# A change to a kernel

A Trainium2 kernel in raw Bass. Each change is traced through the code before it is run; then its result is given, and at the end why.

## The inputs

From the reference program:

~~~python
D_MODEL = 1024
BATCH = 1
SEQ = 512
DEPTH = 2
GRID_W = 64
CTX_LEN = 256
QBLK = 128
ROPE_THETA = 10000.0
EPS = 1e-6
POOL_GROUPS = 4
POOL_CH = 64
POOL_DIM = POOL_GROUPS * POOL_CH
POOL_WINDOWS = (2, 4, 8, 16)
HEAD_DIM = 64
GQA_HEADS = 12
GQA_KV_HEADS = 4
GQA_GROUP = GQA_HEADS // GQA_KV_HEADS
GQA_Q_DIM = GQA_HEADS * HEAD_DIM
GQA_KV_DIM = GQA_KV_HEADS * HEAD_DIM
L0_IN = POOL_DIM + GQA_Q_DIM + 2 * GQA_KV_DIM
L0_MIX = POOL_DIM + GQA_Q_DIM
MLA_HEADS = 8
MLA_NOPE = 64
MLA_ROPE = 32
MLA_QK = MLA_NOPE + MLA_ROPE
MLA_V = 64
MLA_Q_LORA = 384
MLA_KV_LORA = 256
NA_HEADS = 8
NA_HEAD_DIM = 64
NA_DIM = NA_HEADS * NA_HEAD_DIM
NA_ROWS = 8
NA_COLS = 16
L1_IN = MLA_Q_LORA + MLA_KV_LORA + MLA_ROPE + 3 * NA_DIM
L1_MIX = MLA_HEADS * MLA_V + NA_DIM
FFN_DIM = -(-8 * D_MODEL // (3 * 256)) * 256
DEPTH_2 = 1
N_HEADS = D_MODEL // HEAD_DIM
N_MOBA = N_HEADS // 4
N_FOX = (N_HEADS - N_MOBA) // 2
N_DIL = N_HEADS - N_MOBA - N_FOX
N_ALIBI = N_MOBA + N_DIL
def setup_inputs(seed=0):
    out = dict(first_inputs(seed))
    for name, value in second_inputs(seed + 1).items():
        if name != "x":
            out[name + "_2"] = value
    return out
def setup_inputs(seed=0):
    import zlib
    import numpy as np
    out = dict(_drawn_inputs(seed))
    spreads = {}
    factors = {'l0_norm_mix': 3.039,
     'l0_pool_scale': 3.076,
     'l0_q_gain': 8.0,
     'l0_k_gain': 8.0,
     'l1_norm_mix': 6.691,
     'l1_mla_q_a_gain': 8.0,
     'l1_mla_kv_a_gain': 4.081,
     'l1_mla_q_gain': 8.0,
     'l1_mla_k_gain': 8.0,
     'l1_na_q_gain': 8.0,
     'l1_na_k_gain': 8.0,
     'l1_na_rpb': 8.0,
     'attn_norm_2': 2.983,
     'q_gain_2': 6.324,
     'k_gain_2': 6.273,
     'out_gain_2': 37.494,
     'mlp_norm_2': 10.606}
    for name, (base, spread) in spreads.items():
        noise = np.random.default_rng([zlib.crc32(name.encode()), seed]).standard_normal(out[name].shape)
        drawn = base * np.exp(spread * noise) if base else spread * noise
        out[name] = jnp.asarray(drawn.astype(out[name].dtype))
    for name, factor in factors.items():
        out[name] = (out[name] * factor).astype(out[name].dtype)
    return out
~~~

## The kernel

This version passes the check below. Parts that the changes do not touch are left out, as marked.

~~~python
from contextlib import ExitStack
import numpy as np
import concourse.bass as bass
from concourse import mybir
ALU = mybir.AluOpType
ACT = mybir.ActivationFunctionType
F32 = mybir.dt.float32
F32R = mybir.dt.float32r
AX_X = mybir.AxisListType.X
P = 128
D = 1024
KD = D // P
TX, TC = 512, 256
T = TX + TC
# ... lines 15 to 31 left out
X_CTX = ((0, TX), (TX, TC))
# ... lines 33 to 35 left out
    mats = np.zeros((P, 7, P), np.float32)
# ... lines 37 to 56 left out
    rope = np.stack([np.cos(a0), np.sin(a0)], 1).astype(np.float32)
# ... lines 58 to 90 left out
def build(nc, A, out):
    with ExitStack() as ctx:
# ... lines 93 to 101 left out
        xT = sb("xT", [P, KD, T])
# ... lines 103 to 105 left out
        scr = sb("scr", [P, 8, T])
        sq, qr, tmp, rsb = (scr[:, 2 * i:2 * i + 2] for i in range(4))
        ssq = sb("ssq", [P, T])
        rt = sb("rt", [P, 2, TX])
        vreg = sb("vreg", [P, 2 * T])
        rope = sb("rope", [P, 2, TX])
        mats = sb("mats", [P, 6, P])
        qmask = sb("qmask", [12, 6])
        vrow = sb("vrow", [P, 2, P])
        vcol = sb("vcol", [P, 2, P])
        mod = sb("mod", [P, 2, 48, 2])
        amix = sb("amix", [P, 4, KD, 2])
# ... lines 118 to 120 left out
        poolw = sb("poolw", [P, 2, P])
        eps = sb("eps", [P, 1])
# ... lines 123 to 125 left out
        stat = sb("stat", [P, 4, 80])
        ss12 = sb("ss12", [P, 2, 3, 4])
        G = [ctx.enter_context(nc.psum_tensor(f"G{i}", [P, 1024], F32)) for i in range(4)]
        pad_dram = nc.dram_tensor("rpb_padded", (NAH * 15, 47), F32, kind="Internal").ap()
        hhi = big_a[:, 0:KD * T].rearrange("p (k t) -> p k t", k=KD)
        hlo = big_a[:, KD * T:].rearrange("p (k t) -> p k t", k=KD)
        ahi = big_b[:, 0:KD * T].rearrange("p (k t) -> p k t", k=KD)
        alo = big_b[:, KD * T:].rearrange("p (k t) -> p k t", k=KD)
        af, bf = plain_a[:], plain_b[:]
        def part(base, at, *dims):
            n = int(np.prod(dims))
            v = base[:, at:at + n]
            if len(dims) == 1:
                return v
            return v.rearrange("p (a b) -> p a b", a=dims[0])
        ident, ones_d, blk64, ones_q, ones_kv, rot64 = (mats[:, i, :] for i in range(6))
        halves = vrow[:, 0, :]
        q0T, k0T = part(bf, 0, 6, T), part(bf, 6 * T, 2, T)
        PB = 8 * T
        UPW = 8 + TX + 8 + 8 + TC + 8
        upad, ptmp = part(bf, PB, 2, UPW), part(bf, PB + 2 * UPW, 2, UPW)
# ... lines 147 to 179 left out
        rsm3 = rope[0:8, 1, :].rearrange("p (a b) -> p a b", a=4)
        sqg = [ssq[:, 0:TX], arow[:, 0, :]]
        nrm3 = part(bf, 4096, KD, TX)
        fhi = big_b[:, 0:4096].rearrange("p (k t) -> p k t", k=KD)
        flo = big_b[:, 4096:8192].rearrange("p (k t) -> p k t", k=KD)
# ... lines 185 to 191 stand in the diff
            def __init__(self, tiles):
                self.tiles = tiles
            def __getitem__(self, at):
# ... lines 195 to 221 left out
        gfree = [sem(f"gfree{i}") for i in range(4)]
        plan = {}
# ... lines 224 to 233 left out
        def plan_unit(key, split=True, n_dmas=1, r=None):
# ... lines 235 to 243 left out
        def plan_aux(key, group=None):
            if group is None:
                group = cnt["g"]
                cnt["g"] += 1
            plan[key] = (cnt["a"], group)
            cnt["a"] += 1
            return group
        def plan_ada(l, i):
            for q in range(4):
                plan_unit(("ada", l, i, q), split=False)
                if q:
# ... lines 255 to 267 stand in the diff
        def plan_inputs(st, units, vts, sums, two=(), ada=()):
            seq = []
            open_group = None
# ... lines 271 to 293 left out
        def item(s, dst, gain, n, mat, rope=False, raw_at=None, start=True, stop=True, members=None, parts=None):
# ... lines 295 to 297 left out
        at = 0
        for name, n in (("c", 8), ("c_ctx", 8), ("an2", 8), ("mn2", 8), ("pscale", 2), ("qa", 3), ("kva", 2),
                        ("og2", 8), ("q2", 8), ("k2", 8), ("q0", 1), ("k0", 1), ("nq", 1), ("nk", 1),
                        ("mq", 1), ("mk", 1)):
            VC[name] = at
            at += n
# ... lines 304 to 310 stand in the diff
        for i in range(2):
            S0[i] = item(i, k0T[:, i], vc("k0"), T, blk64, rope=True)
        for t, n in enumerate(L0_Q):
# ... lines 314 to 320 stand in the diff
        plan_aux(("pool", 0))
        plan_aux(("pool", 1))
        def plan_square(key, ada=()):
# ... lines 324 to 356 left out
        LAT_Q, LAT = 4, 10
# ... lines 358 to 489 left out
        FOX_TILES = [2, 3, 4]
        GROUPS3 = [(0, 3, 384), (3, 6, 384), (6, 8, 256)]
        FOX_AT = [0, 128, 384, 768]
# ... lines 493 to 536 left out
            if 3 <= n < PA3.n + 3:
                PA3.take(("pv", n - 3))
        PH = {}
# ... lines 540 to 546 stand in the diff
        stage_sems("in2", "fg", "cum")
        stage_sems("latent", "hi", "lo")
        stage_sems("lat", "wkv", "cos", "gain", "table", "krsq", "step", "square", "ss", "std", "tok", "vcopy")
        stage_sems("att2", "rpb0", "rpb1", "mask", "table")
        stage_sems("fin", "x", "copy", "out")
        BASE = {}
        def shared_sems(names, stages):
            for i, name in enumerate(names):
                s = sem(name)
                total = 0
                for st, counts in stages:
                    PH[st, name.split("_")[-1]] = s
                    BASE[st, name.split("_")[-1]] = total
                    total += counts[i]
# ... lines 561 to 565 left out
        shared_sems(("in_vcopy", "in_vdone", "in_square", "in_std", "in_normed", "in_rotated"),
                    [("in0", input_counts(S0, L0_V)), ("in1", input_counts(S1, range(4))),
                     ("in2", input_counts(S2, range(8)))])
        shared_sems(("pair_scores", "pair_max", "pair_prob", "pair_turned", "pair_pta", "pair_ptd", "pair_pv", "pair_ofree",
                     "pair_rs", "pair_rst", "pair_rsm", "pair_rb", "pair_nrm", "pair_hi", "pair_lo"),
                    [(C.st, (C.n, 2 * C.n, 2 * C.n, len(C.by), C.n_act, C.n_dve, C.n, len(C.use), C.tiles, C.tiles, C.tiles)
# ... lines 572 to 578 stand in the diff
        def when(what, count):
            return PH[what], count + BASE.get(what, 0)
        def product_of(key, j=0):
# ... lines 582 to 585 left out
        def auxiliary(key):
            return aux_done, plan[key][0] + 1
        def group_of(key):
            return plan[key][-1]
        def release(ins, key):
            return ins.then_inc(gfree[group_of(key) % 4], 1)
        def free(eng, key):
            eng.sem_inc(gfree[group_of(key) % 4], 1)
        def ps(key, n=T, rows=P):
            return G[group_of(key) % 4][0:rows, 0:n]
        block = ctx.enter_context(nc.Block())
        @block.sync
        def _(sp):
# ... lines 599 to 605 left out
            with nc.allow_non_contiguous_dma(reason="small vectors"):
# ... lines 607 to 611 left out
                for key, src in (("c", two("c", P)), ("c_ctx", rows_of("c_ctx"))):
                    sp.dma_start(vrow[VC[key]:VC[key] + KD, 1, :], src).then_inc(PH["set", "cond"], 16)
                for q in range(RING):
                    load_ada(0, 0, q)
                sp.dma_start(mats[:, 1:6], A["mats"][:, 1:6]).then_inc(PH["set", "mats"], 16)
# ... lines 617 to 623 left out
                    ins = sp.dma_start(raw[:, r % RING, 0:rows, at:at + width], src)
                    ins.then_inc(landed[r % RING], 16)
                    at += width
# ... lines 627 to 633 stand in the diff
                for n in range(len(cols)):
                    if n == 0 or n > len(ada_groups):
                        load(plan[st, "U", n][1], [(w[:, :, c:c + m], m) for c, m in cols[n]])
                    if n < len(ada_groups):
                        load(plan[st, "U", n + 1][1], [(w[:, :, c:c + m], m) for c, m in cols[n + 1]])
                        ada(*ada_groups[n])
# ... lines 640 to 651 left out
            def paired_rows(m):
                r = plan["wout", 0, m][1]
                cols = slice(P * m, P * m + P)
# ... lines 655 to 728 left out
            pool.tensor_copy(zpad[0:NAH * 15, 8:39], zrow[0:NAH * 15, ::-1]).then_inc(PH["set", "pad"], 1)
# ... lines 730 to 778 left out
            def link(ins):
                step[0] += 1
                ins.then_inc(PH["att3", "slope"], 1)
                pool.wait_ge(PH["att3", "slope"], step[0])
# ... lines 783 to 892 left out
        def _(act):
            n_split = cnt["u"]
            def upper(u, j=0):
                r = unit_ring[u]
                act.wait_ge(landed[r % RING], ring_total[r] + 16 * j)
                if u >= 2:
                    act.wait_ge(unit_done, u - 1 + 4 * j)
                act.activation(whi[:, u % 2], raw[:, r % RING], ACT.Copy).then_inc(hi_done, 1)
            chain = [0]
            def link(ins):
                chain[0] += 1
                ins.then_inc(act_step, 1)
                act.wait_ge(act_step, chain[0])
            def root_table():
                act.activation(spare[:], eps[:], ACT.Sqrt)
            def ada(l, i):
                act.wait_ge(*product_of(("ada", l, i, 3)))
                turn = i + 12 * l
                if turn >= 2:
                    act.wait_ge(*auxiliary(("adaT", (turn - 2) // 12, (turn - 2) % 12)))
                key = ("ada", l, i, 3)
                release(act.activation(arow[:, turn % 2, :], G[group_of(key) % 4][:, 0:512], ACT.Copy), key)
            def residual_square(i, m, n):
                act.wait_ge(*when((f"res{i}", "x"), m + 1))
                if m >= 2:
                    act.wait_ge(*when((f"res{i}", "ssq"), m - 1))
                act.activation(sq[:, m % 2, 0:n], xT[:, m, 0:n], ACT.Square).then_inc(PH[f"res{i}", "sq"], 1)
            def norm(i, ranges, shift):
                n = sum(r[1] for r in ranges)
                act.wait_ge(*auxiliary(("norm", i)))
                release(act.activation(rsb[:, 1, 0:n // P], ps(("norm", i), n // P), ACT.Sqrt, bias=eps[:, 0:1]),
                        ("norm", i))
                act.wait_ge(gfree[group_of(("norm", i)) % 4], group_of(("norm", i)) // 4 + 1)
                act.sem_inc(PH[f"norm{i}", "std"], 1)
                for k in range(KD):
                    act.wait_ge(*when((f"norm{i}", "tmp"), k + 1))
                    for q, (t0, w) in enumerate(ranges):
                        ins = act.activation(hhi[:, k, t0:t0 + w], tmp[:, k % 2, t0:t0 + w], ACT.Identity,
                                             bias=shift(k, q))
                    ins.then_inc(PH[f"norm{i}", "hi"], 1)
            def inputs(st, sums, vts, n_units, other, prefetch=True, ada_groups=()):
                vs = sorted(vts)
                done_std = 0
                for n in range(n_units + 1):
                    if n < n_units:
# ... lines 938 to 954 left out
                        if n in sums:
# ... lines 956 to 962 left out
                            order = it["parts"] or whole
# ... lines 964 to 968 left out
                            for out_at, (src_at,) in order(sq[:, s % 2, 0:w], (ps(key, w),)):
                                ins = act.activation(out_at, src_at, ACT.Square)
                            ins.then_inc(PH[st, "square"], 1)
                            act.wait_ge(*when((st, "square"), s + 1))
                            free(act, key)
                        if n in other:
# ... lines 975 to 981 stand in the diff
                        w = it["n"]
                        act.wait_ge(*auxiliary(key))
                        if done_std >= 2:
                            act.wait_ge(*when((st, "normed"), done_std - 1))
                        root = act.activation(rsb[:, done_std % 2, 0:w], ps(key, w), ACT.Sqrt, bias=eps[:, 0:1])
                        root.then_inc(PH[st, "std"], 1)
# ... lines 988 to 1002 left out
            def exponentials(C, n):
                if n >= C.n:
                    return
                for h in range(2):
# ... lines 1007 to 1009 left out
                    act.activation(p, p, ACT.Exp, bias=stat[:, 0, c:c + 1], scale=-1.0,
                                   accum_out=stat[:, 1, c:c + 1]).then_inc(PH[C.st, "prob"], 1)
# ... lines 1012 to 1148 left out
                                               sq[:, b // 2:b // 2 + 1, 0:n], ACT.Copy).then_inc(PH[sems, "hi"], 1)
# ... lines 1150 to 1162 left out
                                           sq[:, b % 2:b % 2 + 1, 0:n], ACT.Copy).then_inc(PH[sems, "hi"], 1)
# ... lines 1164 to 1183 left out
            act.dma_start(xtok[:, 0:4, :], A["x"].rearrange("a (t p) d -> p (a t) d", p=P)).then_inc(PH["set", "xload"], 16)
            act.dma_start(xtok[:, 4:6, :], A["ctx"].rearrange("a (t p) d -> p (a t) d", p=P)).then_inc(PH["set", "xload"], 16)
            act.wait_ge(*auxiliary("cond"))
            act.wait_ge(*when(("set", "cszero"), 1))
            act.activation(cs[:, :, 0], ps("cond")[:, 0:KD], ACT.Silu)
            act.activation(cs[:, :, 1], ps("cond")[:, KD:2 * KD], ACT.Silu).then_inc(PH["set", "silu"], 1)
            act.wait_ge(PH["set", "silu"], 1)
            free(act, "cond")
            with nc.allow_non_contiguous_dma(reason="small vectors"):
# ... lines 1193 to 1199 stand in the diff
                    act.dma_start(vrow[at:at + n, 0, :], rows_of(name)).then_inc(PH["set", "rows"], 16)
                    at += n
                for key, src in (("an2", two("attn_norm_2", P)),
# ... lines 1203 to 1209 left out
                for key, name in (("q0", "l0_q_gain"), ("k0", "l0_k_gain"), ("nq", "l1_na_q_gain"), ("nk", "l1_na_k_gain")):
                    for i in range(2):
                        act.dma_start(vrow[VC[key]:VC[key] + 1, 1, HD * i:HD * i + HD],
                                     A[name].rearrange("(a p) -> a p", a=1)).then_inc(PH["set", "rows"], 16)
# ... lines 1214 to 1236 stand in the diff
                    act.activation(upad[:, i, 8:8 + TX], g[:, 0:TX], ACT.Copy)
                    ins = act.activation(upad[:, i, 24 + TX:24 + T], g[:, TX:T], ACT.Copy)
                    release(ins, key)
                return f
            inputs("in0", S0, L0_V, 12, {n: pool_tile(i) for i, n in enumerate(L0_POOL)}, ada_groups=ADA_IN0)
            for i in range(2):
                key = ("pool", i)
                act.wait_ge(*auxiliary(key))
                act.activation(hhi[:, i, :], ps(key), ACT.Copy, scale=vc("pscale", i)).then_inc(PH["in0", "pooly"], 1)
# ... lines 1246 to 1300 left out
        def _(pe):
            def take_group(g):
                if g >= 4:
                    pe.wait_ge(gfree[g % 4], g // 4)
            def unit(key, rhi, rlo, ranges, k_tiles=KD, j=0, h_ready=None):
                u, r, g = plan[key]
                pe.wait_ge(raw_free[r % RING], r // RING + 1 + j)
                if g >= 4:
                    pe.wait_ge(gfree[g % 4], g // 4 + j)
                for k in range(k_tiles):
                    if h_ready is not None:
                        pe.wait_ge(*when(h_ready[:2], k + 1 + (h_ready[2] if len(h_ready) > 2 else 0)))
                    for t0, w in ranges:
                        o = G[g % 4][:, t0:t0 + w]
                        pe.matmul(o, whi[:, u % 2, k], rlo[:, k, t0:t0 + w], start=k == 0, stop=False)
# ... lines 1316 to 1322 stand in the diff
                    take_group(g)
                for at, k in enumerate(order):
                    if at >= after:
                        pe.wait_ge(*when(h_ready, at - after + 1))
                    for i, key in enumerate(keys):
                        u, _, g = plan[key]
                        for t0, w in ranges_of(i):
                            o = G[g % 4][:, t0:t0 + w]
                            pe.matmul(o, whi[:, u % 2, k], rhs[1][:, k, t0:t0 + w], start=at == 0, stop=False)
                            pe.matmul(o, wlo[:, u % 2, k], rhs[0][:, k, t0:t0 + w], start=False, stop=False)
# ... lines 1333 to 1338 stand in the diff
                for q in range(4):
                    r = plan["ada", l, i, q][1]
                    pe.wait_ge(landed[r % RING], ring_total[r])
                    w = raw[:, r % RING].rearrange("p (a b) c -> p a (b c)", a=2)
                    for k in range(2):
                        cg = 2 * (q % 2) + k
                        mm = pe.matmul(G[g % 4][32 * cg:32 * cg + 32, 0:512], cs[:, 2 * q + k, :], w[:, k],
                                       start=q < 2, stop=q >= 2)
                    mm.then_inc(raw_free[r % RING], 1)
            def ada_turn(l, i):
                a, g = plan["adaT", l, i]
                turn = i + 12 * l
                key = ("ada", l, i, 3)
                pe.wait_ge(gfree[group_of(key) % 4], group_of(key) // 4 + 1)
                pe.wait_ge(*when(("set", "adasel"), 1))
                take_group(g)
                for b in range(4):
                    mm = pe.matmul(G[g % 4][:, 2 * b:2 * b + 2], arow[:, turn % 2, P * b:P * b + P], adasel[:],
                                   start=True, stop=True)
                aux(mm)
            def latent_rows():
# ... lines 1360 to 1363 left out
                for n in range(LAT + 2):
                    if n < LAT:
# ... lines 1366 to 1371 left out
                        for k, w in enumerate(weights):
                            for t0 in range(0, width, 512):
                                t1 = min(t0 + 512, width)
                                mm = pe.matmul(G[g % 4][:, t0:t1], x[:, k], w[:, t0:t1], start=k == 0,
                                               stop=k == len(weights) - 1)
                        aux(mm)
                    if n >= 2:
# ... lines 1379 to 1381 left out
                        for h in range(MH):
                            mm = pe.transpose(G[g % 4][0:MQK, P * h:P * h + P], tokens_of(n - 2)[:, h], ident)
                        aux(mm)
            def latent_key_rows():
# ... lines 1386 to 1388 left out
                for t in range(6):
                    mm = pe.transpose(G[g % 4][:, MROPE * t:MROPE * t + MROPE], krbuf[HD:MQK, P * t:P * t + P],
                                      ident[HD:MQK, HD:MQK])
                aux(mm)
            def aux(mm):
                mm.then_inc(aux_done, 1)
            def norm(i, n):
                a, g = plan["norm", i]
                pe.wait_ge(*when((f"res{i}", "ssq"), KD))
                take_group(g)
                for t in range(n // P):
                    mm = pe.matmul(G[g % 4][:, t:t + 1], ssq[:, P * t:P * t + P], ones_d[:, 0:1], start=True, stop=True)
                aux(mm)
                a, g = plan["spread", i]
                take_group(g)
                pe.wait_ge(*when((f"norm{i}", "diag"), 1))
                for t0 in range(0, n, 512):
                    w = min(512, n - t0)
                    mm = pe.matmul(G[g % 4][:, t0:t0 + w], ones_d, rsb[:, 0, t0:t0 + w], start=True, stop=True)
                aux(mm)
# ... lines 1409 to 1423 stand in the diff
                    a, g = plan[st, op, n]
                    if op == "V":
                        i = vs.index(n)
                        pe.wait_ge(*when((st, "vcopy"), i + 1))
                        take_group(g)
                        tiles = 4 if st == "in2" else 6
                        for t in range(tiles):
                            mm = pe.transpose(G[g % 4][:, P * t:P * t + P], tmp[:, i % 2, P * t:P * t + P], ident)
                    elif op == "S":
# ... lines 1433 to 1436 left out
                        for t0 in range(0, it["n"], 512):
                            w = min(512, it["n"] - t0)
                            mm = pe.matmul(G[g % 4][:, t0:t0 + w], it["mat"], sq[:, it["s"] % 2, t0:t0 + w],
                                           start=it["start"], stop=it["stop"])
                    else:
                        it = sums[n]
                        pe.wait_ge(*when((st, "normed"), normed_before(sums, it["s"] + 1)))
                        take_group(g)
                        mm = pe.matmul(G[g % 4][:, 0:TX], rot64, it["dst"][:, 0:TX], start=True, stop=True)
                    aux(mm)
            def all_groups(g_done):
                for q in range(4):
                    uses = (g_done - q + 3) // 4
                    if uses > 0:
                        pe.wait_ge(gfree[q], uses)
# ... lines 1452 to 1455 left out
            def pair_scores(C, n):
# ... lines 1457 to 1461 left out
                for c in range(len(heads[0]["ks"])):
                    for h in range(2):
                        kt, c0, wk = heads[h]["ks"][c]
                        mm = pe.matmul(C.scores(n, h)[:, c0:c0 + wk], heads[h]["q"], kt, start=True, stop=True)
                mm.then_inc(PH[C.st, "scores"], 1)
            def pair_turn(C, n, g):
# ... lines 1468 to 1474 left out
                for i, (h, j) in enumerate(C.groups[n][g]):
                    at = 512 * (u % 2) + P * i
                    mm = pe.transpose(G[2][:, at:at + P], C.probs(n, h)[:, P * j:P * j + P], ident)
                mm.then_inc(PH[C.st, "turned"], 1)
            def pair_values(C, m):
# ... lines 1480 to 1487 left out
                for j in range(n_keys):
                    for h in range(2):
                        at = P * (n_keys * h + j)
                        mm = pe.matmul(o[HD * h:HD * h + HD, 0:P], heads[h]["vs"][j], C.turned(m)[:, at:at + P],
# ... lines 1492 to 1573 left out
            def ffn(l, chunks, ranges, h_ready):
                per = 4 if l == 2 else 2
                tiles = 0
                for c, (f0, nf) in enumerate(chunks):
# ... lines 1578 to 1589 left out
                    for b in range(4):
                        unit(("down", l, c, b), ahi, alo, ranges, k_tiles=nf, h_ready=first if b == 0 else None)
                    for b in range(4, 8):
                        unit(("down", l, c, b), ahi, alo, ranges, k_tiles=nf)
            pe.wait_ge(*when(("set", "cond"), 48))
# ... lines 1595 to 1620 stand in the diff
            for i in range(2):
                a, g = plan["pool", i]
                take_group(g)
                for t0, w in X_CTX:
                    mm = pe.matmul(G[g % 4][:, t0:t0 + w], poolw[:, i, :], dT[:, i, t0:t0 + w], start=True, stop=True)
# ... lines 1626 to 1670 left out
            for t in range(4):
                a, g = plan["xout", t]
                take_group(g)
                for m in range(KD):
                    mm = pe.transpose(G[g % 4][:, P * m:P * m + P], xT[:, m, P * t:P * t + P], ident)
                aux(mm)
        @block.vector
        def _(dve):
            dve_step = PH["set", "steps"]
            chain = [0]
            def mark(ins):
                chain[0] += 1
                return ins.then_inc(dve_step, 1)
            def link(ins):
                mark(ins)
                dve.wait_ge(dve_step, chain[0])
            def ada_columns(l, i):
                key = ("adaT", l, i)
                dve.wait_ge(*auxiliary(key))
                release(dve.tensor_tensor(mod[:, l, 4 * i:4 * i + 4, :], ps(key, 8).rearrange("p (a b) -> p a b", b=2),
                                          vcol[:, 0, 64 * l + 4 * i:64 * l + 4 * i + 4].rearrange("p (a b) -> p a b", b=1)
                                          .broadcast_to([P, 4, 2]), ALU.add), key)
            def modulation_gain(l, s):
                key = ("adaT", l, (24 * s + 15) // 4)
                dve.wait_ge(gfree[group_of(key) % 4], group_of(key) // 4 + 1)
                gains = vcol[:, 0, 64 * l + 48 + 8 * s:64 * l + 56 + 8 * s]
                link(dve.scalar_tensor_tensor(out=amix[:, 2 * l + s], in0=mod[:, l, 24 * s + 8:24 * s + 16, :], scalar=1.0,
                                              in1=gains.rearrange("p (a b) -> p a b", b=1).broadcast_to([P, KD, 2]),
                                              op0=ALU.add, op1=ALU.mult))
            def sum_squares(i, m, n):
                dve.wait_ge(*when((f"res{i}", "sq"), m + 1))
                if m == 0:
                    ins = dve.tensor_copy(ssq[:, 0:n], sq[:, 0, 0:n])
                else:
                    dve.wait_ge(*when((f"res{i}", "ssq"), m))
                    ins = dve.tensor_tensor(ssq[:, 0:n], ssq[:, 0:n], sq[:, m % 2, 0:n], ALU.add)
                ins.then_inc(PH[f"res{i}", "ssq"], 1)
            def norm(i, ranges, gain, shift):
# ... lines 1709 to 1719 left out
                inv = ps(("spread", i), n)
                for k in range(KD + 1):
                    if k < KD:
                        if k >= 2:
                            dve.wait_ge(*when((f"norm{i}", "h"), k - 1))
                        for q, (t0, w) in enumerate(ranges):
                            ins = dve.scalar_tensor_tensor(out=tmp[:, k % 2, t0:t0 + w], in0=xT[:, k, t0:t0 + w],
                                                           scalar=gain(k, q), in1=inv[:, t0:t0 + w],
                                                           op0=ALU.mult, op1=ALU.mult)
                        ins.then_inc(PH[f"norm{i}", "tmp"], 1)
                        if k == KD - 1:
                            dve.wait_ge(*when((f"norm{i}", "tmp"), KD))
                            free(dve, ("spread", i))
                    if k >= 1:
                        dve.wait_ge(*when((f"norm{i}", "hi"), k))
                        for q, (t0, w) in enumerate(ranges):
                            ins = dve.scalar_tensor_tensor(out=hlo[:, k - 1, t0:t0 + w], in0=tmp[:, (k - 1) % 2, t0:t0 + w],
                                                           scalar=shift(k - 1, q),
                                                           in1=hhi[:, k - 1, t0:t0 + w].bitcast(F32),
                                                           op0=ALU.add, op1=ALU.subtract)
                        ins.then_inc(PH[f"norm{i}", "h"], 1)
            def inputs(st, sums, vts, n_units, vdst, extra=None, ada_groups=()):
# ... lines 1742 to 1748 stand in the diff
                        dve.wait_ge(*auxiliary(key))
                        vdst(i, key)
                    if n - 1 in sums and sums[n - 1]["stop"]:
                        it, key = sums[n - 1], (st, "S", n - 1)
                        w = it["n"]
                        dve.wait_ge(*when((st, "std"), done + 1))
                        rs = rsb[:, done % 2, 0:w]
                        release(dve.reciprocal(rs, rs), key)
                        dve.wait_ge(gfree[group_of(key) % 4], group_of(key) // 4 + 1)
                        members = it["members"] or [(qr[:, it["s"] % 2, 0:w], it["dst"][:, 0:w], it["gain"])]
                        for src, dst, gain in members:
                            ins = dve.scalar_tensor_tensor(out=dst, in0=src, scalar=gain, in1=rs,
                                                           op0=ALU.mult, op1=ALU.mult)
                        ins.then_inc(PH[st, "normed"], 1)
                        done += 1
# ... lines 1764 to 1769 stand in the diff
                        release(dve.tensor_tensor(rt[:, 0, :], ps(key, TX), rope[:, 1, :], ALU.mult), key)
                        link(dve.tensor_tensor(rt[:, 1, :], it["dst"][:, 0:TX], rope[:, 0, :], ALU.mult))
                        dve.wait_ge(gfree[group_of(key) % 4], group_of(key) // 4 + 1)
                        dve.tensor_tensor(it["dst"][:, 0:TX], rt[:, 1, :], rt[:, 0, :],
                                          ALU.add).then_inc(PH[st, "rotated"], 1)
                    if extra and n in extra:
                        extra[n]()
            def pair_evacuate(C, n):
# ... lines 1778 to 1782 left out
                for h in range(2):
                    c = 2 * n + h
                    bias = C.units[n]["heads"][h]["bias"]
                    if bias is None:
                        ins = dve.tensor_scalar(C.probs(n, h), C.scores(n, h), -1.0, None, ALU.mult, ALU.min,
                                                accum_out=stat[:, 0, c:c + 1])
                    else:
                        ins = dve.tensor_tensor_reduce(C.probs(n, h), C.scores(n, h), bias, -1.0, 3.0e38, ALU.add, ALU.min,
                                                       accum_out=stat[:, 0, c:c + 1])
# ... lines 1792 to 1849 left out
            def rotated_rows(t, x, cos, sin):
                dve.tensor_tensor(t[0], x, cos, ALU.mult)
                for half in range(2):
                    ins = dve.tensor_tensor(rope_half(t[1], half), rope_half(x, 1 - half), rope_half(sin, half), ALU.mult)
# ... lines 1854 to 2003 left out
            def residual(key, m, ranges, gate, j=0, dyn=False):
                g = group_of(key) % 4
                for q, (t0, w) in enumerate(ranges):
                    x = xT[:, bass.ds(j * 4 + m, 1), t0:t0 + w] if dyn else xT[:, m:m + 1, t0:t0 + w]
                    src = G[g][:, t0:t0 + w].rearrange("p (a t) -> p a t", a=1)
                    if gate is None:
                        ins = dve.tensor_tensor(x, src, x, ALU.add)
                    else:
                        ins = dve.scalar_tensor_tensor(out=x, in0=src, scalar=gate(m, q, j, dyn), in1=x,
# ... lines 2013 to 2033 left out
            def ffn(l, chunks, ranges, gate, last_i):
# ... lines 2035 to 2037 left out
                for c, (f0, nf) in enumerate(chunks):
# ... lines 2039 to 2056 left out
                            dve.wait_ge(*when((sems, "hi"), t + 1 + 2 * j))
# ... lines 2058 to 2067 left out
                            dve.wait_ge(*when((sems, "hi"), t + 1 + 4 * j))
# ... lines 2069 to 2080 left out
                    else:
                        with dve.Fori(0, 2) as j:
                            for b in range(4):
                                key = ("down", l, c, b)
                                dve.wait_ge(*product_of(key, j))
                                residual(key, b, ranges, gate, j, dyn=True).then_inc(gfree[group_of(key) % 4], 1)
            mark(dve.memset(eps[:], EPS))
            dve.wait_ge(*when(("set", "cond"), 48))
            dve.tensor_reduce(adasel[:], ident.rearrange("p (a b) -> p b a", b=32)[:, 0:2, :], AX_X,
                              ALU.add).then_inc(PH["set", "adasel"], 1)
            dve.wait_ge(*when(("set", "cond"), 48))
# ... lines 2092 to 2097 stand in the diff
            dve.tensor_copy(vcol[:, 1, 0:VROWS2], ps("vec")[:, P:P + VROWS2]).then_inc(PH["set", "cols"], 1)
            dve.wait_ge(*when(("set", "cols"), 1))
            mark(dve.memset(vcol[HD:MQK, 1, VC["mq"]:VC["mk"] + 1], 1.0))
            dve.wait_ge(dve_step, chain[0])
            scaled = ((VC["q2"], 8, HD), (VC["q0"], 1, HD), (VC["nq"], 1, HD), (VC["mq"], 1, MQK))
            for c0, w, d in scaled:
                ins = mark(dve.tensor_scalar(vcol[:, 1, c0:c0 + w], vcol[:, 1, c0:c0 + w], float(d) ** -0.5, None, ALU.mult))
# ... lines 2105 to 2128 stand in the diff
                dve.wait_ge(gfree[group_of(key) % 4], group_of(key) // 4 + 1)
                dve.sem_inc(PH["in0", "vdone"], 1)
            inputs("in0", S0, L0_V, 12, v0_tile, None, ADA_IN0)
            for i in range(2):
                key = ("pool", i)
                dve.wait_ge(*when(("in0", "pooly"), i + 1))
                ins = dve.scalar_tensor_tensor(out=hlo[:, i, :], in0=ps(key), scalar=vc("pscale", i),
# ... lines 2136 to 2203 left out
~~~

## The check

Each version is built for the chip and then run in the instruction-level simulator with its race detector on. The run must end, and the outputs must be finite and agree with the reference within bounds. A version can fail by a data race, a semaphore race, a deadlock, NaN or inf, wrong values, a read of memory that it has not written, or a refusal by the build. The simulator fills memory that was never written with NaN and refuses most reads of bytes that still belong to an earlier tile.

## Change 1, to the kernel above

~~~diff
--- before.py
+++ after.py
@@ -185,7 +185,7 @@
         gsig = part(vreg, 0, 3, TX)
         cum = rope[:, 0, :]
         lsig = rope[:, 1, :]
-        xtok = part(af, 0, 6, D)
+        xtok, xn = part(af, 0, 6, D), part(bf, 0, KD, T)
         ostage = part(af, 0, 4, D)
         zpad, zrow = part(bf, 0, 47), part(bf, 128, 31)
         class Tiles:
@@ -255,13 +255,15 @@
                     cnt["g"] -= 1
                     plan["ada", l, i, q] = plan["ada", l, i, q][:2] + (cnt["g"] - 1,)
         plan_aux("cond")
-        XIN_AFTER = ((0, 1), (2, 3, 4), (5, 6, 7), ())
-        for i in range(4):
+        XIN_AFTER = ((0, 1, 2, 3), (4, 5), (6, 7))
+        for i in range(3):
             plan_ada(0, i)
             plan_aux(("adaT", 0, i - 1) if i else "vec")
+            if i == 1:
+                plan_aux(("spread", 0))
             for m in XIN_AFTER[i]:
                 plan_aux(("xin", m))
-        plan_aux(("adaT", 0, 3))
+        plan_aux(("adaT", 0, 2))
         def plan_norm(n):
             plan_aux(("norm", n))
             plan_aux(("spread", n))
@@ -304,7 +306,6 @@
         VROWS2 = at
         def vc(name, i=0):
             return vcol[:, 1, VC[name] + i:VC[name] + i + 1]
-        plan_norm(0)
         S0, L0_Q, L0_POOL, L0_V = {}, range(4, 10), (2, 3), (10, 11)
         L0_COLS = {0: [(1024, 128)], 1: [(1152, 128)], 2: [(0, 128)], 3: [(128, 128)],
                    10: [(1280, 128)], 11: [(1408, 128)]}
@@ -314,7 +315,8 @@
             a = 6 * (t // 3) + t % 3
             L0_COLS[n] = [(256 + HD * a, HD), (256 + HD * (a + 3), HD)]
             S0[n] = item(2 + t, q0T[:, t], vc("q0"), T, blk64, rope=True)
-        ADA_IN0 = [(0, 4 + i) for i in range(8)]
+        LAST_GAIN = (0, 3)
+        ADA_IN0 = [LAST_GAIN] + [(0, 4 + i) for i in range(8)]
         ADA_WOUT0 = [(1, i) for i in range(7)]
         ADA_DOWN0 = [None] + [(1, 7 + i) for i in range(5)]
         plan_inputs("in0", L0_COLS, L0_V, S0, two=L0_Q, ada=ADA_IN0)
@@ -540,7 +542,7 @@
         def stage_sems(st, *names):
             for n in names:
                 PH[st, n] = sem(f"{st}_{n}")
-        stage_sems("set", "cond", "tables", "zero", "rows", "cols", "xload", "padrow", "pad", "poolw", "poolz",
+        stage_sems("set", "xact", "gain", "rest", "xnorm", "cond", "tables", "zero", "rows", "cols", "xload", "padrow", "pad", "poolw", "poolz",
                    "silu", "b", "icnt", "band", "steps", "mats", "cszero", "adasel", "halves", "tri")
         stage_sems("in0", "pooling", "pooled", "pooly", "pooldone")
         stage_sems("in1", "kr")
@@ -572,7 +574,7 @@
                       + (C.tiles * len(C.spread),) * 2 + n_split) for C, n_split in ((PA0, (12, 12)), (PA1, (0, 0)), (PA2, (4, 4)), (PA3, (8, 8)))])
         stage_sems("att3", "slope", "foxtab", "cumrow", "foxrow", "rowfree", "square", "added", "gsum", "gcopy", "gstd",
                    "gdiag", "gspread", "scaled", "gated", "slopetab")
-        shared_sems(("res_x", "res_sq", "res_ssq"), [(f"res{i}", (KD,) * 3) for i in range(6)])
+        shared_sems(("res_x", "res_sq", "res_ssq"), [("res0", (4, 0, 0))] + [(f"res{i}", (KD,) * 3) for i in range(1, 6)])
         shared_sems(("norm_std", "norm_diag", "norm_tmp", "norm_hi", "norm_h"), [(f"norm{i}", (1, 1, KD, KD, KD)) for i in range(6)])
         shared_sems(("ffn_act", "ffn_prod", "ffn_hi", "ffn_lo"),
                     [(f"ffn{i}", (n // P,) * 4) for i, n in enumerate((FFN, FFN, FF2))])
@@ -627,7 +629,7 @@
             def ada(l, i):
                 for q in range(4):
                     load_ada(l, i, q)
-            for i in range(1, 4):
+            for i in range(1, 3):
                 ada(0, i)
             def inputs(st, name, cols, ada_groups=()):
                 w = columns(name) if len(A[name].shape) == 2 else A[name].rearrange("a (k p) n -> p (a k) n", p=P)
@@ -975,7 +977,7 @@
                             other[n](key)
                         if ada_groups:
                             next_upper(key, prefetch or n + 2 < n_units)
-                        if n < len(ada_groups):
+                        if n < len(ada_groups) and ada_groups[n] != LAST_GAIN:
                             ada(*ada_groups[n])
                     if n - 1 in sums and sums[n - 1]["stop"]:
                         it, key = sums[n - 1], (st, "S", n - 1)
@@ -1193,7 +1195,6 @@
                 def rows_of(name, width=P):
                     return A[name].rearrange("(a p) -> a p", p=width)
                 two = lambda name, w: A[name].rearrange("a (b p) -> (a b) p", p=w)
-                act.dma_start(rope[:], A["rope"][:, 0:2]).then_inc(PH["set", "tables"], 16)
                 at = 0
                 for name in ("l0_ada_b", "l0_norm_mix", "l0_norm_ffn", "l1_ada_b", "l1_norm_mix", "l1_norm_ffn"):
                     n = A[name].shape[0] // P
@@ -1214,23 +1215,51 @@
                 for key, name in (("mq", "l1_mla_q_gain"), ("mk", "l1_mla_k_gain")):
                     act.dma_start(vrow[VC[key]:VC[key] + 1, 1, 0:HD],
                                  A[name].rearrange("(a p) -> a p", a=1)[:, 0:HD]).then_inc(PH["set", "rows"], 16)
+            act.wait_ge(PH["set", "steps"], 4)
+            root_table()
+            act.wait_ge(*when(("set", "padrow"), 32))
+            act.wait_ge(*when(("set", "xload"), 32))
+            for t in range(6):
+                ins = act.activation(bf[:, D * t:D * t + D], xtok[:, t, :], ACT.Square,
+                                     accum_out=stat[:, 2, t:t + 1])
+            ins.then_inc(PH["set", "rest"], 1)
+            act.wait_ge(*when(("set", "rest"), 1))
+            act.activation(rsb[:, 1, 0:6], stat[:, 2, 0:6], ACT.Sqrt, bias=eps[:, 0:1],
+                           scale=1.0 / D).then_inc(PH["norm0", "std"], 1)
+            ada(0, 0)
+            act.wait_ge(*auxiliary("vec"))
+            act.dma_start(halves[0:12], A["mats"][0:12, 6]).then_inc(PH["set", "halves"], 16)
+            for i in (1, 2):
+                ada(0, i)
+                for m in XIN_AFTER[i]:
+                    key = ("xin", m)
+                    act.wait_ge(*auxiliary(key))
+                    release(act.activation(xT[:, m, :], ps(key), ACT.Copy), key)
+                    act.wait_ge(gfree[group_of(key) % 4], group_of(key) // 4 + 1)
+                    act.sem_inc(PH["set", "xact"], 1)
+            upper(0)
+            upper(1)
+            def first_norm(k):
+                act.wait_ge(*when(("set", "xnorm"), k + 1))
+                for q, (t0, w) in enumerate(X_CTX):
+                    ins = act.activation(hhi[:, k, t0:t0 + w], xn[:, k, t0:t0 + w], ACT.Identity,
+                                         bias=mod[:, 0, k, q:q + 1], scale=amix[:, 0, k, q:q + 1])
+                ins.then_inc(PH["norm0", "hi"], 1)
+            act.wait_ge(*when(("set", "gain"), 1))
+            for k in range(4):
+                first_norm(k)
+            ada(*LAST_GAIN)
+            act.wait_ge(*when(("set", "gain"), 2))
+            for k in range(4, KD):
+                first_norm(k)
+            with nc.allow_non_contiguous_dma(reason="small vectors"):
+                act.dma_start(rope[:], A["rope"][:, 0:2]).then_inc(PH["set", "tables"], 16)
                 act.dma_start(dT, A["icnt"]).then_inc(PH["set", "icnt"], 16)
                 act.dma_start(bfox[:], A["b_forget_2"].rearrange("a b -> b a")).then_inc(PH["set", "b"], 16)
                 act.wait_ge(*when(("set", "poolz"), 1))
                 for g in range(4):
                     o = HD * (g % 2)
                     act.dma_start(poolw[o:o + HD, g // 2, o:o + HD], A["l0_pool_w"][g]).then_inc(PH["set", "poolw"], 16)
-            for i in range(4):
-                ada(0, i)
-                if i == 0:
-                    act.wait_ge(*auxiliary("vec"))
-                    act.dma_start(halves[0:12], A["mats"][0:12, 6]).then_inc(PH["set", "halves"], 16)
-                for m in XIN_AFTER[i]:
-                    residual_square(0, m, T)
-            root_table()
-            upper(0)
-            upper(1)
-            norm(0, X_CTX, lambda k, q: mod[:, 0, k, q:q + 1])
             def pool_tile(i):
                 def f(key):
                     g = ps(key)
@@ -1316,7 +1345,7 @@
                         pe.matmul(o, wlo[:, u % 2, k], rhi[:, k, t0:t0 + w], start=False, stop=False)
                         mm = pe.matmul(o, whi[:, u % 2, k], rhi[:, k, t0:t0 + w], start=False, stop=k == k_tiles - 1)
                 mm.then_inc(unit_done, 1)
-            def first_units(keys, ranges_of, h_ready, rhs=(hhi, hlo), order=range(KD), after=0):
+            def first_units(keys, ranges_of, h_ready, rhs=(hhi, hlo), order=range(KD), after=0, between={}):
                 for key in keys:
                     _, r, g = plan[key]
                     pe.wait_ge(raw_free[r % RING], r // RING + 1)
@@ -1333,6 +1362,8 @@
                             mm = pe.matmul(o, whi[:, u % 2, k], rhs[0][:, k, t0:t0 + w], start=False, stop=at == KD - 1)
                         if at == KD - 1:
                             mm.then_inc(unit_done, 1)
+                    if at in between:
+                        between[at]()
             def ada(l, i):
                 g = plan["ada", l, i, 0][2]
                 take_group(g)
@@ -1409,15 +1440,14 @@
             def inputs(st, sums, vts, rhs, n_units, ranges_of, h_ready=None):
                 vs = sorted(vts)
                 for op, n in plan[st, "seq"]:
-                    if op == "A":
-                        ada(*n)
-                        continue
-                    if op == "AT":
-                        ada_turn(*n)
+                    if op in ("A", "AT"):
+                        if n != LAST_GAIN:
+                            (ada if op == "A" else ada_turn)(*n)
                         continue
                     if op == "U":
                         if n == 0:
-                            first_units([(st, "U", 0), (st, "U", 1)], ranges_of, h_ready)
+                            late = {1: lambda: ada(*LAST_GAIN), 2: lambda: ada_turn(*LAST_GAIN)} if st == "in0" else {}
+                            first_units([(st, "U", 0), (st, "U", 1)], ranges_of, h_ready, between=late)
                         elif n > 1:
                             unit((st, "U", n), rhs[0], rhs[1], ranges_of(n))
                         continue
@@ -1595,26 +1625,31 @@
             a, g = plan["cond"]
             aux(pe.transpose(G[g % 4][:, 0:2 * KD], vrow[0:2 * KD, 1, :], ident[0:2 * KD, 0:2 * KD]))
             pe.wait_ge(*when(("set", "silu"), 1))
-            for i in range(4):
+            for i in range(3):
                 ada(0, i)
                 if i:
                     ada_turn(0, i - 1)
                 else:
-                    pe.wait_ge(*when(("set", "tables"), 16))
                     pe.wait_ge(*when(("set", "rows"), 16 * 24))
                     a, g = plan["vec"]
                     pe.transpose(G[g % 4][:, 0:P], vrow[:, 0, :], ident)
                     aux(pe.transpose(G[g % 4][:, P:P + VROWS2], vrow[0:VROWS2, 1, :], ident[0:VROWS2, 0:VROWS2]))
                     pe.wait_ge(*when(("set", "xload"), 32))
+                if i == 1:
+                    a, g = plan["spread", 0]
+                    pe.wait_ge(*when(("set", "mats"), 16))
+                    pe.wait_ge(*when(("norm0", "diag"), 1))
+                    take_group(g)
+                    for t0, w in X_CTX:
+                        mm = pe.matmul(G[g % 4][:, t0:t0 + w], ones_d, rsb[:, 0, t0:t0 + w], start=True, stop=True)
+                    aux(mm)
                 for m in XIN_AFTER[i]:
                     a, g = plan["xin", m]
                     take_group(g)
                     for t in range(6):
                         mm = pe.transpose(G[g % 4][:, P * t:P * t + P], xtok[:, t, P * m:P * m + P], ident)
                     aux(mm)
-            pe.wait_ge(*when(("set", "mats"), 16))
-            ada_turn(0, 3)
-            norm(0, T)
+            ada_turn(0, 2)
             inputs("in0", S0, L0_V, (hhi, hlo), 12, lambda n: X_CTX, h_ready=("norm0", "h"))
             pe.wait_ge(*when(("in0", "pooled"), 1))
             pe.wait_ge(*when(("set", "poolw"), 64))
@@ -1742,7 +1777,7 @@
                 vs = sorted(vts)
                 done = rotated = 0
                 for n in range(1, n_units + 2):
-                    if n - 1 < len(ada_groups):
+                    if n - 1 < len(ada_groups) and ada_groups[n - 1] != LAST_GAIN:
                         ada_columns(*ada_groups[n - 1])
                     if n - 1 in vts:
                         key, i = (st, "V", n - 1), vs.index(n - 1)
@@ -1764,6 +1799,7 @@
                     if n - 2 in sums and sums[n - 2]["rope"]:
                         it, key = sums[n - 2], (st, "R", n - 2)
                         dve.wait_ge(*auxiliary(key))
+                        dve.wait_ge(*when(("set", "tables"), 16))
                         if rotated:
                             dve.wait_ge(*when((st, "rotated"), rotated))
                         rotated += 1
@@ -2092,6 +2128,7 @@
             mark(dve.tensor_reduce(qmask[:], ident[0:12, 0:12].rearrange("p (a b) -> p a b", b=2), AX_X, ALU.add))
             mark(dve.memset(zero8[:], 0.0))
             mark(dve.memset(stat[:], 0.0))
+            mark(dve.memset(upad[:], 0.0))
             dve.wait_ge(*auxiliary("vec"))
             link(dve.tensor_copy(vcol[:, 0, :], ps("vec")[:, 0:P]))
             key = "vec"
@@ -2105,24 +2142,56 @@
             dve.wait_ge(dve_step, chain[0])
             dve.sem_inc(PH["set", "cols"], 1)
             free(dve, "vec")
-            for i in range(4):
-                if i:
-                    ada_columns(0, i - 1)
-                for m in XIN_AFTER[i]:
-                    key = ("xin", m)
-                    dve.wait_ge(*auxiliary(key))
-                    dve.tensor_copy(xT[:, m, :], ps(key)).then_inc(PH["res0", "x"], 1)
-                    dve.wait_ge(*when(("res0", "x"), m + 1))
-                    free(dve, key)
-                    if m >= 1:
-                        sum_squares(0, m - 1, T)
-            sum_squares(0, KD - 1, T)
-            ada_columns(0, 3)
-            modulation_gain(0, 0)
-            with nc.allow_non_contiguous_dma(reason="edges"):
-                mark(dve.memset(upad[:], 0.0))
+            for m in XIN_AFTER[0]:
+                key = ("xin", m)
+                dve.wait_ge(*auxiliary(key))
+                dve.tensor_copy(xT[:, m, :], ps(key)).then_inc(PH["res0", "x"], 1)
+                dve.wait_ge(*when(("res0", "x"), m + 1))
+                free(dve, key)
+            dve.wait_ge(*when(("norm0", "std"), 1))
+            link(dve.reciprocal(rsb[:, 1, 8:14], rsb[:, 1, 0:6]))
+            dve.scalar_tensor_tensor(out=rsb[:, 0, 0:T].rearrange("p (a b) -> p a b", b=P),
+                                     in0=ident.rearrange("p (a b) -> p a b", a=1).broadcast_to([P, 6, P]), scalar=float(D),
+                                     in1=rsb[:, 1, 8:14].rearrange("p (a b) -> p a b", b=1).broadcast_to([P, 6, P]),
+                                     op0=ALU.mult, op1=ALU.mult).then_inc(PH["norm0", "diag"], 1)
+            ada_columns(0, 0)
+            key = ("spread", 0)
+            dve.wait_ge(*auxiliary(key))
+            release(dve.tensor_copy(ssq[:], ps(key)), key)
+            dve.wait_ge(gfree[group_of(key) % 4], group_of(key) // 4 + 1)
+            dve.wait_ge(*when(("set", "padrow"), 32))
+            for m in range(KD):
+                if m == 4:
+                    ada_columns(0, 1)
+                if m >= 4:
+                    dve.wait_ge(*when(("set", "xact"), m - 3))
+                dve.tensor_tensor(xn[:, m, :], xT[:, m, :], ssq[:], ALU.mult).then_inc(PH["set", "xnorm"], 1)
+            def first_gain(i):
+                ada_columns(0, i)
+                key, ks = ("adaT", 0, i), slice(4 * (i - 2), 4 * (i - 2) + 4)
+                dve.wait_ge(gfree[group_of(key) % 4], group_of(key) // 4 + 1)
+                gains = vcol[:, 0, 48:56][:, ks].rearrange("p (a b) -> p a b", b=1).broadcast_to([P, 4, 2])
+                dve.scalar_tensor_tensor(out=amix[:, 0, ks], in0=mod[:, 0, 8:16][:, ks], scalar=1.0, in1=gains,
+                                         op0=ALU.add, op1=ALU.mult).then_inc(PH["set", "gain"], 1)
+                dve.wait_ge(*when(("set", "gain"), i - 1))
+            def first_norm(k0):
+                for k in range(k0, k0 + 4):
+                    if k >= 2:
+                        dve.wait_ge(*when(("norm0", "h"), k - 1))
+                    for q, (t0, w) in enumerate(X_CTX):
+                        ins = dve.tensor_scalar(tmp[:, k % 2, t0:t0 + w], xn[:, k, t0:t0 + w], amix[:, 0, k, q:q + 1],
+                                                mod[:, 0, k, q:q + 1], ALU.mult, ALU.add)
+                    ins.then_inc(PH["norm0", "tmp"], 1)
+                    dve.wait_ge(*when(("norm0", "tmp"), k + 1))
+                    dve.wait_ge(*when(("norm0", "hi"), k + 1))
+                    dve.tensor_tensor(hlo[:, k, :], tmp[:, k % 2, :], hhi[:, k, :].bitcast(F32),
+                                      ALU.subtract).then_inc(PH["norm0", "h"], 1)
+            dve.wait_ge(*when(("set", "xnorm"), KD))
+            first_gain(2)
+            first_norm(0)
+            first_gain(3)
+            first_norm(4)
             dve.wait_ge(dve_step, chain[0])
-            norm(0, X_CTX, lambda k, q: amix[:, 0, k, q:q + 1], lambda k, q: mod[:, 0, k, q:q + 1])
             def v0_tile(i, key):
                 dst = v0[:, :, P * i:P * i + P]
                 release(dve.tensor_copy(dst, ps(key).rearrange("p (a b) -> p a b", a=6)), key)
~~~

### Trace

1. The diff in order.
- `xn` is a view of `bf` columns 0..6143.
- `XIN_AFTER` becomes three entries, `("spread", 0)` is planned after adaT(0,0), and `plan_norm(0)` is gone.
- `ADA_IN0` gains (0,3) in front.
- New semaphores are xact, gain, rest and xnorm (norm0's diag, std, tmp, hi and h are kept). `res0` counts become (4,0,0).
- SP issues ada 1 and 2 only; (0,3) moves into `inputs`.
- ACT skips `LAST_GAIN` in `inputs`, loads `rope` later, squares `xtok` rows, evacuates xin 4..7 and writes `hhi`.
- PE gets `between`, new prologue order and no tables wait.
- DVE skips `LAST_GAIN`, waits on tables before rope, clears `upad` early, and builds the diagonal, `xn`, gains and `hlo`.

2. Do plan order and PE order agree in the prologue? Groups by plan: cond 0, ada0 1, vec 2, xin0-3 3..6, ada1 7, adaT0 8, spread 9, xin4-5 10, 11, ada2 12, adaT1 13, xin6-7 14, 15, adaT2 16. PE issues `ada(0, i)`, `ada_turn(0, i - 1)` or vec, spread at `i == 1`, the xins, and `ada_turn(0, 2)` last. The sequences are equal, so the `aux_done` counts name the right products.

3. Can the group waits close a cycle?
- Group 5 needs ada0 released by ACT. ACT reaches `ada(0, 0)` after steps 4, padrow, xload and the squares, none of which needs group 5.
- Group 8 needs xin1 (DVE). Group 9 needs xin2 and diag; diag needs std and xin0..3, all earlier.
- Group 11 needs ada1, which ACT evacuates before xin4. Group 12 needs adaT0, which DVE takes right after diag.
- Group 13 needs spread, copied by DVE before its `m == 4` turn. Group 15 needs xin5. Group 16 needs ada2.
There is no cycle.

4. ACT waits `steps` >= 4. The DVE marks in order are eps, qmask, zero8, stat, then `upad` as the fifth. Value 4 covers eps and stat, so `root_table()`, the bias and the `stat[:, 2, t]` accumulators are on initialised bytes. A fixed count elsewhere in left-out lines would be shifted by the early `upad` mark; none is printed.

5. Scratch overlap: squares write `bf[:, 0:6144]`, where `zpad` and `zrow` also live. `act.wait_ge(*when(("set", "padrow"), 32))` precedes them; the DMAs that raise padrow are left out, though 32 fits a load plus a store. `upad` starts at `PB` = 8*768 = 6144, exactly past `xn`. DVE writes `xn` after std, and std follows `rest` 1, so the square writes are finished.

6. Statistics: ACT forms sqrt(sum/1024 + eps) at `rsb[:, 1, 0:6]`. DVE inverts to columns 8:14 and links. The diagonal is ident * 1024 * inverse, shape [P, 6, P] on output and both inputs. The spread multiplies by `ones_d`, whose old use on `ssq` with an eps bias and no scale makes it 1/1024. Column 128t+p then holds the inverse of token p of tile t, the same layout as the transposes give `xT`. The value is correct.

7. `xn`: m = 0..3 read `xT` that DVE wrote and waited for through res0 x; m = 4 waits xact 1, m = 7 waits xact 4. ACT raises xact after the group's `gfree` count, so the copy has completed. `ssq` is waited through spread's `gfree`. These reads are ordered.

8. Gains: adaT2 writes mod 8..11, adaT3 12..15. `first_gain(2)` has ks 0:4, gives `amix` 0..3 and reads mod 8..11; `first_gain(3)` has ks 4:8 and mod 12..15. The explicit `gfree` wait covers the fresh mod; the `gain` wait of 1 then 2 covers `amix`. ACT waits gain 1 before k 0..3 and 2 before 4..7. Shift mod 0..7 came from adaT 0 and 1, earlier on strict-FIFO DVE.

9. The DVE norm loop: k=0 writes tmp 0, waits tmp 1 and hi 1, writes `hlo`, h = 1. k=2 waits h 1 before reusing tmp 0; k=7 waits h 6. ACT's `hhi` is scale*x+bias of the same `xn`, and the difference is small even with separate rounding. Totals are tmp, hi, h = 8 and std, diag = 1, equal to the shared counts that set norm1's base. Res0 x rises 4 times and sq and ssq never, matching (4,0,0). The two pointer scalars are both fp32, legal on the Vector engine according to the Trainium skill (VectorE: DVE Perf Modes).

10. The nested turn: does (0,3) fit its plan slots? U0 and U1 take 17 and 19. If A is planned after U0 and AT after U1, they are 18 and 20. At at=1 PE has h >= 2; `ada` needs `gfree[2]` >= 4, groups 2, 6, 10, 14, the last released by ACT. At at=2 the turn needs ACT's `ada(*LAST_GAIN)`, placed after its four `first_norm` calls, and `gfree[0]` >= 5, the last being adaT2, released in `first_gain(2)`. Then DVE makes gain 2 and h 5..8 follow.

11. What if S(0) sat before AT(0,3) in the sequence? The aux count for AT would be one too high, DVE would stop in `first_gain(3)`, and PE would wait for h 5: a deadlock. The body of `plan_inputs` is left out. The printed DVE consumer takes `ada_columns(*ada_groups[n - 1])` before V and S of the same n, which fits AT first. This stays the main open point.

12. Raw ring: ada 0..2 use r 0..11, U0 12, U1 13, A 14..17 in SP's order. `upper(0)` and `upper(1)` come before ACT's norm work and need no `unit_done` for u < 2, so their raw slots can be freed early. With nine ada groups, SP loads U9 at n=8 and U10, U11 at n=10, 11; none is missed or doubled.

13. PSUM: the nested ada and turn write other G tensors than U0 and U1. By the Trainium skill (PSUM — Partial Sum Buffer), a starting matmul clears bits only in its own bank and quadrants, so the open sums survive.

14. Moved loads: `rope` is issued before ACT enters `inputs`, and every printed rope read there follows `dve.wait_ge(*when(("set", "tables"), 16))`. PE's `mats` wait now precedes spread, the first use of `ones_d`. `halves` still follows vec. `dT` is loaded later; its consumer's wait is in left-out lines.

15. Reuse of `xn` by `k0T` and `q0T`: DVE writes these in `inputs` after waiting hi 8, so ACT's reads are over, and after waiting tmp 8, so its own reads are over too. ACT's writes to `upad` come after the early clear, ordered through std and gain.

16. Weighing: no printed line yields a fault. The riskiest new access is PE's nested `ada_turn(*LAST_GAIN)`, closed by `take_group` and the aux count if AT directly follows A. A deadlock there is the main alternative. The forecast is a pass.

Verdict before the run: it passes the check (chance of passing: 76 in 100).

### Result

The version passed the check. It also gave the right result on a Trainium2 chip.

## Why change 1 passed

A near version failed with a data race:

~~~text
RaceCondition: Single-core race (core 0)
READ(eps) without proper synchronization with prior op WRITE(eps) which is DVE instruction #1, but this READ is only synchronized with DVE instructions through #0.
Prior Instruction I-16581 : DVE Memset out=[dt.float32@eps_set:[[1, 128], [1, 1]]] mode=Const constant=897988541  update:S[set_steps]++1
Current Instruction I-1868 : ACT Activation out=[dt.float32@spare_set:[[1, 128], [1, 1]]] in=[dt.float32@eps_set:[[1, 128], [1, 1]], 0, 1, 0] func=ActivationFunctionType.Sqrt 
~~~

From that version to this one:

~~~diff
--- before.py
+++ after.py
@@ -1216,8 +1216,10 @@
                     act.dma_start(vrow[VC[key]:VC[key] + 1, 1, 0:HD],
                                  A[name].rearrange("(a p) -> a p", a=1)[:, 0:HD]).then_inc(PH["set", "rows"], 16)
+            act.wait_ge(PH["set", "steps"], 4)
             root_table()
+            act.wait_ge(*when(("set", "padrow"), 32))
             act.wait_ge(*when(("set", "xload"), 32))
             for t in range(6):
-                ins = act.activation(scr[:, 0:2].rearrange("p a b -> p (a b)")[:, 0:D], xtok[:, t, :], ACT.Square,
+                ins = act.activation(bf[:, D * t:D * t + D], xtok[:, t, :], ACT.Square,
                                      accum_out=stat[:, 2, t:t + 1])
             ins.then_inc(PH["set", "rest"], 1)
@@ -1471,5 +1473,4 @@
                         pe.wait_ge(*when((st, "normed"), normed_before(sums, it["s"] + 1)))
                         take_group(g)
-                        pe.wait_ge(*when(("set", "mats"), 16))
                         mm = pe.matmul(G[g % 4][:, 0:TX], rot64, it["dst"][:, 0:TX], start=True, stop=True)
                     aux(mm)
@@ -1799,4 +1800,5 @@
                         it, key = sums[n - 2], (st, "R", n - 2)
                         dve.wait_ge(*auxiliary(key))
+                        dve.wait_ge(*when(("set", "tables"), 16))
                         if rotated:
                             dve.wait_ge(*when((st, "rotated"), rotated))
~~~

The easiest place to break is ACT's early `root_table()`. It reads `eps[:]`, which DVE fills with `mark(dve.memset(eps[:], EPS))`. In the kernel before the change, `root_table()` came after the `residual_square` calls. Those wait for DVE's `res0` x counts, and DVE raises them after the eps memset. The change removes that chain and moves the table load ahead of the xload wait and the squares.

The new line `act.wait_ge(PH["set", "steps"], 4)` replaces the lost order. DVE's first four marks are eps, `qmask`, `zero8` and `stat`, so the value 4 covers eps. It also covers `stat`, which the squares fill through `accum_out`.

The near version lacks this wait. Its message names the pair: DVE Memset I-16581, which updates `set_steps`, and ACT Activation I-1868, a Sqrt from eps into spare, "only synchronized with DVE instructions through #0". The message supplies the rule: a read on one engine needs a semaphore order after the write on another. The Trainium skill's overview says the same of unsynchronised engines.

The nested (0,3) turn is the other risk. `if n != LAST_GAIN` and `between=late` run it once, between the k turns of U0 and U1. ACT's `ada(*LAST_GAIN)` follows its first four `first_norm` calls, which need nothing from that turn.

The trace in hindsight. Step 4 decided it: it counted the marks and closed the eps read, the very pair the near version lost, and the `stat` writes.

Step 15 is false in "ordered through std and gain". ACT raises std and DVE waits on it, so std cannot hold ACT back. Gain does, after DVE's `link` has waited out the `upad` mark.

Step 8 rests the shift columns on "strict-FIFO DVE". The VectorE page says queue order does not make a same-engine read-after-write safe. `dve.wait_ge(*when(("set", "xnorm"), KD))` closes it.

Step 11 left the A and AT order open in the unprinted `plan_inputs`; the pass settles that no deadlock arises. Step 5's padrow reading and step 6's value of `ones_d` also rested on left-out lines.

To carry over. When a change moves an engine's read ahead of the waits that used to precede it, find which of them ordered the operand's first write. Then count the increments that any replacement wait covers, constants such as `eps` included.
